# A change to a kernel

A Trainium2 kernel in raw Bass. Each change is traced through the code before it is run; then its result is given, and at the end why.

## The inputs

From the reference program:

~~~python
D_MODEL = 1024
BATCH = 1
SEQ = 1024
DEPTH = 1
ATT_HEADS = 8
ATT_HEAD_DIM = 64
ATT_WIDTH = ATT_HEADS * ATT_HEAD_DIM
Q_BLOCK = 128
FORGET_BIAS_CENTER = 2.0
GM_GROUPS = 4
GM_GROUP_DIM = 128
GM_WIDTH = GM_GROUPS * GM_GROUP_DIM
GM_CHUNK = 128
PEER_HEADS = 8
PEER_KEY_DIM = 256
PEER_HALF = PEER_KEY_DIM // 2
N_KEYS = 128
N_EXPERTS = N_KEYS * N_KEYS
PEER_TOPK = 16
PEER_TOK_BLOCK = 128
IN_COLS = 3 * ATT_WIDTH + ATT_HEADS + 2 * GM_WIDTH + 2 * D_MODEL
SPLIT_POINTS = (ATT_WIDTH, 2 * ATT_WIDTH, 3 * ATT_WIDTH, 3 * ATT_WIDTH + ATT_HEADS,
                3 * ATT_WIDTH + ATT_HEADS + 2 * GM_WIDTH,
                3 * ATT_WIDTH + ATT_HEADS + 2 * GM_WIDTH + D_MODEL)
EPS = 1e-6
kernel_name = "fox_gmlp_peer_adaln_hybrid"
_drawn_inputs = setup_inputs
def setup_inputs(seed: int = 0) -> dict:
    key = jax.random.key(seed)
    ks = jax.random.split(key, 20)
    nrm = jax.random.normal
    L, D = DEPTH, D_MODEL
    return {
        "x": nrm(ks[0], (BATCH, SEQ, D), jnp.float32),
        "c": nrm(ks[1], (BATCH, D), jnp.float32),
        "w_mod": nrm(ks[2], (L, D, 6 * D), jnp.float32) * (0.5 * D ** -0.5),
        "b_mod": nrm(ks[3], (L, 6 * D), jnp.float32) * 0.02,
        "norm1_g": 1.0 + 0.05 * nrm(ks[4], (L, D), jnp.float32),
        "w_in": nrm(ks[5], (L, D, IN_COLS), jnp.float32) * D ** -0.5,
        "b_forget": FORGET_BIAS_CENTER + 0.5 * nrm(ks[6], (L, ATT_HEADS), jnp.float32),
        "ln_v_g": 1.0 + 0.05 * nrm(ks[7], (L, GM_WIDTH), jnp.float32),
        "w_spatial": nrm(ks[8], (L, GM_GROUPS, GM_CHUNK, GM_CHUNK), jnp.float32) * GM_CHUNK ** -0.5,
        "b_spatial": 1.0 + 0.1 * nrm(ks[9], (L, GM_GROUPS, GM_CHUNK), jnp.float32),
        "w_branch_a": nrm(ks[10], (L, ATT_WIDTH, D), jnp.float32) * ATT_WIDTH ** -0.5,
        "w_branch_b": nrm(ks[11], (L, GM_WIDTH, D), jnp.float32) * GM_WIDTH ** -0.5,
        "w_out": nrm(ks[12], (L, D, D), jnp.float32) * D ** -0.5,
        "norm2_g": 1.0 + 0.05 * nrm(ks[13], (L, D), jnp.float32),
        "w_query": nrm(ks[14], (L, D, PEER_HEADS * PEER_KEY_DIM), jnp.float32) * D ** -0.5,
        "sub_keys": nrm(ks[15], (L, PEER_HEADS, 2, N_KEYS, PEER_HALF), jnp.float32) * PEER_HALF ** -0.5,
        "expert_u": nrm(ks[16], (L, N_EXPERTS, D), jnp.float32) * D ** -0.5,
        "expert_v": nrm(ks[17], (L, N_EXPERTS, D), jnp.float32) * PEER_HEADS ** -0.5,
        "final_g": 1.0 + 0.05 * nrm(ks[18], (D,), jnp.float32),
    }
def setup_inputs(seed=0):
    import zlib
    import numpy as np
    out = dict(_drawn_inputs(seed))
    spreads = {}
    factors = {'b_mod': 3.358,
     'norm1_g': 4.522,
     'b_forget': 2.716,
     'ln_v_g': 8.0,
     'b_spatial': 4.318,
     'norm2_g': 14.066}
    for name, (base, spread) in spreads.items():
        noise = np.random.default_rng([zlib.crc32(name.encode()), seed]).standard_normal(out[name].shape)
        drawn = base * np.exp(spread * noise) if base else spread * noise
        out[name] = __import__('jax').numpy.asarray(drawn.astype(out[name].dtype))
    for name, factor in factors.items():
        out[name] = (out[name] * factor).astype(out[name].dtype)
    return out
~~~

## The kernel

This version passes the check below. Parts that the changes do not touch are left out, as marked.

~~~python
from contextlib import ExitStack
import concourse.bass as bass
from concourse import mybir
F32 = mybir.dt.float32
F32R = mybir.dt.float32r
BF16 = mybir.dt.bfloat16
F16 = mybir.dt.float16
U32 = mybir.dt.uint32
ALU = mybir.AluOpType
ACT = mybir.ActivationFunctionType
AX = mybir.AxisListType
P = 128
D = 1024
SEQ = 1024
KD = D // P
TT = SEQ // P
HALF = 512
NH, DH = 8, 64
# ... lines 19 to 21 left out
PH, TOPK, NKEYS = 8, 16, 128
# ... lines 23 to 30 left out
GATHERED = 3
# ... lines 32 to 37 left out
RETRIEVE = "retrieve"
# ... lines 39 to 45 left out
        self.bank = [self.psum[:, n, :] for n in range(8)]
# ... lines 47 to 74 left out
    def at(self, name, kb, shape, dt=F32):
        return self.nc.alloc_sbuf_tensor_at(name, shape, dt, offset=BASE + int(kb * KB))
# ... lines 77 to 93 left out
class WeightRing:
    def __init__(self, core, tag, raw, hi, lo, cw=CW, free=4, lasting=False):
# ... lines 96 to 101 left out
        self.products = core.sem(f"{tag}_products", lasting)
        self.evicted = core.sem(f"{tag}_evicted", lasting)
    def load(self, sp, s, i, parts, ahead=False):
# ... lines 105 to 110 left out
    def split_hi(self, nc, act, s, i, unit, parts=1):
        act.wait_ge(self.loaded[s], (i + 1) * 16 * parts)
        act.wait_ge(self.products, unit + 1)
        nc.scalar.activation(self.halves[s].hi[:], self.raw[s][:], ACT.Copy).then_inc(self.hi_done[s], 1)
    def split_lo(self, unit_of, eng, s, i, unit):
        eng.wait_ge(self.hi_done[s], i + 2)
        eng.wait_ge(self.products, unit + 1)
# ... lines 118 to 122 left out
    def produced(self, unit):
        return unit + 1 + self.FREE + 1
    def channels_unit(self, nc, pe, bank, s, nb, x, half, unit, kbs=range(KD), xk=0):
# ... lines 126 to 131 left out
    def unit(self, nc, pe, out, unit, operands):
# ... lines 133 to 135 left out
        last.then_inc(self.products, 1)
# ... lines 137 to 148 left out
class Norm:
# ... lines 150 to 164 left out
        at = slice(half * TT // 2, (half + 1) * TT // 2)
        nc.scalar.activation(self.root[:, at], self.ss[:, at], ACT.Sqrt).then_inc(self.root_done, 1)
    def invert(self, nc, dve, half):
        at = slice(half * TT // 2, (half + 1) * TT // 2)
        dve.wait_ge(self.ss_done, half + 1)
        nc.vector.tensor_scalar(self.ss[:, at], self.ss[:, at], 1.0 / D, EPS, ALU.mult, ALU.add).then_inc(self.ms_done, 1)
        dve.wait_ge(self.root_done, half + 1)
        nc.vector.reciprocal(self.rstd[:, at], self.root[:, at]).then_inc(self.rstd_done, 1)
    def scale_by_scalar(self, nc, act, half):
        act.wait_ge(self.rstd_done, half + 1)
        for t in self.ACT_TILES[half]:
            nc.scalar.activation(self.xn[:, t, :], self.xs[:, t, :], ACT.Copy, scale=self.rstd[:, t:t + 1]).then_inc(self.by_act, 1)
# ... lines 177 to 183 left out
class Begin:
    def __init__(self, nc, core, t, ring, sk, w_query, sub_keys, h):
        self.nc, self.core, self.t, self.ring, self.sk, self.w_query, self.sub_keys, self.h = nc, core, t, ring, sk, w_query, sub_keys, h
# ... lines 187 to 193 left out
    def prime_tensor(self, pe):
        pe.sem_inc(self.ring.products, self.ring.FREE + 1)
# ... lines 196 to 211 left out
    def copy(self, act, n):
        act.wait_ge(self.sk_turned, n + 1)
        self.nc.scalar.activation(self.sk_t[:, 4 * n:4 * n + 4, :].rearrange("d a k -> d (a k)"), self.core.bank[2 + n % 2],
                                  ACT.Copy).then_inc(self.sc_copied, 1)
# ... lines 216 to 218 left out
class Middle:
    U = 8
    NC = D // CW
    def __init__(self, nc, core, t, x, w_a, w_b, w_out, y, yb_hi, yb_lo, m, h2, x2_dram, begin):
        self.nc, self.core, self.t, self.begin = nc, core, t, begin
# ... lines 224 to 240 left out
        self.products, self.evicted = core.sem("mg_products"), core.sem("mg_evicted")
# ... lines 242 to 275 left out
        at = self.out_columns(c) * CW
# ... lines 277 to 284 left out
    def sync(self, sp):
# ... lines 286 to 293 left out
        sp.wait_ge(self.products, self.U * self.NC)
        sp.dma_start(self.g1[:], self.t.gate_rows[0:1, :].to_broadcast([P, D])).then_inc(self.g_in, 16)
# ... lines 296 to 310 left out
    def split_hi(self, act, c):
        act.wait_ge(self.loaded[c % 2], (c // 2 + 1) * 32)
        if c >= 2:
            act.wait_ge(self.products, self.U * (c - 1))
        k = slice(0, KD if c else 4)
        self.nc.scalar.activation(self.halves[c % 2].hi[:, k], self.raw[c % 2][:, k], ACT.Copy).then_inc(self.hi_done, 1)
    def split_first_hi(self, act, weighed, done):
        act.wait_ge(self.loaded[0], 32)
        act.wait_ge(weighed, done)
        self.nc.scalar.activation(self.first.hi[:], self.raw[0][:, 4:8], ACT.Copy).then_inc(self.first_split, 1)
# ... lines 321 to 327 left out
    def split_lo(self, eng, unit_of, c):
        eng.wait_ge(self.hi_done, c + 1)
        if c >= 2:
            eng.wait_ge(self.products, self.U * (c - 1))
# ... lines 332 to 334 left out
    def split_out_hi(self, act, c):
        act.wait_ge(self.out_loaded[c % 2], (c // 2 + 1) * 16)
        act.wait_ge(self.products, self.U * (3 if c == 0 else 4))
        self.nc.scalar.activation(self.out_halves[c].hi[:], self.raw[c % 2][:], ACT.Copy).then_inc(self.out_hi, 1)
# ... lines 339 to 384 left out
    def weigh(self, dve, n):
        nc = self.nc
        c, b, half, side = self.units[n]
        to, k = slice(half * HALF, (half + 1) * HALF), 2 * half
        own, other = (4, 2 * b + half) if c == 0 else (k, k + 1)
        dve.wait_ge(self.products, n + 1)
# ... lines 391 to 402 left out
    def vector(self, dve):
# ... lines 404 to 415 left out
        def normed(tile):
            at = slice(tile, tile + 1)
            dve.wait_ge(self.squared, tile + 1)
            nc.vector.tensor_scalar(self.ss[:, at], self.ss[:, at], 1.0 / D, EPS, ALU.mult, ALU.add).then_inc(self.averaged, 1)
# ... lines 420 to 443 left out
        c, b, half, side = self.units[n]
# ... lines 445 to 456 left out
    def merge(self, pe, ops):
        for n, m, end, out, lhsT, rhs in ops:
            if n == 0 and m == 0:
                pe.wait_ge(self.first_split, 2)
            elif m == 0 and (n == 4 or n >= self.U and n % self.U == 0):
                pe.wait_ge(self.hi_done, n // self.U + 1)
                pe.wait_ge(self.lo_done, n // self.U + 1)
# ... lines 464 to 466 left out
            if m == end - 1:
                last.then_inc(self.products, 1)
    def tensor(self, pe):
# ... lines 470 to 482 left out
        for n, (c, tile) in enumerate(self.order):
            tokens = slice(tile * P, (tile + 1) * P)
            if n < 2 * self.NC:
# ... lines 486 to 488 left out
                pe.wait_ge(self.evicted, self.U * self.NC - 3 + (2, 0, 3, 1)[b])
# ... lines 490 to 518 left out
def front(nc, core, t, x, c_in, b_mod, norm1_g, norm2_g, ln_v_g, b_forget, norm, ring, ring_g, w_in, w_mod, w_spatial, b_spatial,
# ... lines 520 to 596 left out
        half = 1 - n // 4
# ... lines 598 to 601 left out
    with nc.Block() as block:
# ... lines 603 to 708 left out
        def _(dve):
# ... lines 710 to 826 left out
            def gating(n):
# ... lines 828 to 831 left out
                to = slice(half * HALF, (half + 1) * HALF)
# ... lines 833 to 867 left out
            def split_gate(n):
                if n == 0:
                    dve.wait_ge(ring.products, ring.produced(first[LAST] - 1))
# ... lines 871 to 879 left out
            def shift(u):
# ... lines 881 to 890 left out
                nc.vector.tensor_tensor_reduce(out=prob[u % 4][:, 0:n], in0=ps[:, 0:n], in1=decay[s][:, 0:n], scale=1.0,
# ... lines 892 to 896 left out
            def scale(u):
# ... lines 898 to 924 left out
            scale(0)
            scale(1)
            split_gate(1)
            for m in range(PAIRS):
# ... lines 929 to 935 left out
                scale(2 * m + 2)
# ... lines 937 to 940 left out
                scale(2 * m + 3)
# ... lines 942 to 966 left out
        @block.tensor
        def _(pe):
            pe.sem_inc(ring.products, ring.FREE + 1)
            pe.sem_inc(ring_g.products, ring_g.FREE + 1)
# ... lines 971 to 991 left out
            def scale_sums(part):
                pe.wait_ge(pr_multiplied, 2 * part + 2)
                for b in range(2):
                    last = nc.tensor.matmul(mod_at(part)[:, 6 + b:7 + b], pr_sum[:, HALF + b * P:HALF + (b + 1) * P], ones, start=True, stop=True)
# ... lines 996 to 1005 left out
            def first_slot(n):
                k, half = norm_units[n]
                tokens = slice(half * HALF, (half + 1) * HALF)
# ... lines 1009 to 1011 left out
                for nb in range(2):
# ... lines 1013 to 1015 left out
                    if k == KD - 1:
                        last.then_inc(ring.products, 1)
# ... lines 1018 to 1089 left out
            def gate_ops(g):
                n, half = g // 2, g % 2
                ops = [(w[:, kb, :], hh[:, kb, half * HALF:(half + 1) * HALF])
                       for w, hh in passes(ring_g.halves[n % 2], h) for kb in range(KD)]
                return [(g, m, len(ops), lhsT, rhs) for m, (lhsT, rhs) in enumerate(ops)]
            def gate(pe, ops):
                for g, m, end, lhsT, rhs in ops:
# ... lines 1097 to 1101 left out
                    if m == end - 1:
                        last.then_inc(ring_g.products, 1)
            def score(u):
# ... lines 1105 to 1111 left out
                for b in range(qt // 4 + 1):
                    n = min(HALF, (qt + 1) * P - b * HALF)
                    diagonal = b == qt // 4
                    for first_half, k_half in ((True, k_hi[s]), (False, k_lo[s])):
                        nc.tensor.matmul(core.bank[2 * (u % 2) + b][:, 0:n], q[s][:, qt * P:(qt + 1) * P],
                                         k_half[:, b * HALF:b * HALF + n], start=first_half, stop=not first_half and not diagonal)
# ... lines 1118 to 1195 left out
        @block.scalar
        def _(act):
# ... lines 1198 to 1211 left out
            def copy_row(part):
                act.wait_ge(row_product, part + 1)
                nc.scalar.activation(pr_row[0:1, part * CW:(part + 1) * CW], core.bank[7][0:1, 0:CW], ACT.Copy)
                act.drain().then_inc(row_done, 1)
            def affine(n):
# ... lines 1217 to 1219 left out
                if n >= 4:
                    act.wait_ge(norm.halved, n - 3)
                    nc.scalar.activation(h.hi[:, k, half * HALF:(half + 1) * HALF], src, ACT.Identity, bias=t.b1[:, k:k + 1],
                                         scale=t.a1[:, k:k + 1])
                nc.scalar.activation(norm.tmp[n % 4][:], src, ACT.Identity, bias=t.b1[:, k:k + 1],
                                     scale=t.a1[:, k:k + 1]).then_inc(norm.affine, 1)
# ... lines 1226 to 1251 left out
            for n, (kind, col, c, per) in enumerate(slots):
                if 0 < n < LAST:
                    ring.split_hi(nc, act, (n + 1) % 2, (n + 1) // 2, free_at(n + 1))
                elif n == LAST:
                    act.wait_ge(ring.products, ring.produced(first[LAST] - 1))
                    ring_g.split_hi(nc, act, 0, 0, 0)
                for j in range(per):
                    at = first[n] + j
                    act.wait_ge(ring.products, ring.produced(at))
# ... lines 1261 to 1263 left out
                    elif kind == "v":
                        ins = nc.scalar.activation(v[:, 4 * c:4 * c + 4, j, :], bank[:, 0:CW].rearrange("p (a d) -> p a d", a=4), ACT.Copy)
                    elif kind == "u":
                        ins = nc.scalar.activation(u_t[:, 2 * c + j % 2, (j // 2) * HALF:(j // 2 + 1) * HALF],
                                                   bank[:], ACT.Gelu_apprx_tanh)
                    elif kind == "f":
                        ins = nc.scalar.activation(z[0:NH, j * HALF:(j + 1) * HALF], bank[0:NH, :], ACT.Identity,
                                                   bias=t.b_forget[0:NH, 0:1])
                    else:
# ... lines 1273 to 1276 left out
                        nc.scalar.activation(staged_r[use % 2][:], bank[:], ACT.Copy).then_inc(qk_hi, 1)
# ... lines 1278 to 1282 left out
                if n == F + 1:
# ... lines 1284 to 1286 left out
                    nc.scalar.activation(e[0:NH, :], e[0:NH, :], ACT.Ln, bias=1.0).then_inc(ln_done, 1)
            def split_gate(n):
                ring_g.split_hi(nc, act, n % 2, n // 2, 2 * n - 1 if n >= 2 else 0)
            def evict_gate(r):
                act.wait_ge(ring_g.products, ring_g.produced(r))
# ... lines 1292 to 1294 left out
                nc.scalar.activation(staged[r % 2][:], core.bank[7], ACT.Copy).then_inc(ring_g.evicted, 1)
            def exp(u):
# ... lines 1297 to 1299 left out
                nc.scalar.activation(prob[u % 4][:, 0:n], prob[u % 4][:, 0:n], ACT.Exp, bias=neg[:, u % 4:u % 4 + 1],
                                     scale=DH ** -0.5, accum_out=total[:, u % 4:u % 4 + 1]).then_inc(exped, 1)
            def raise_weights(m, r):
# ... lines 1303 to 1305 left out
                nc.scalar.activation(weight_hi[c % 2][:, 0:n], core.bank[4 + c % 2][:, 0:n], ACT.Copy).then_inc(weight_raised, 1)
            def raise_v(hd):
# ... lines 1308 to 1315 left out
                nc.scalar.activation(v_halves[hd % 2][:, :, 0:DH], v[:, hd], ACT.Copy).then_inc(v_split, 1)
            def copy_rest(m):
                act.wait_ge(weighed, first_piece(m + 1))
                wait(act, folded, 2 * m)
                nc.scalar.activation(rest[:], core.bank[6][DH:2 * DH, m % 2 * 2 * P:(m % 2 + 1) * 2 * P], ACT.Copy).then_inc(folded, 1)
            def raise_y(n):
                cb, to = y_part(n)
                act.wait_ge(folded, 16 * cb + (12 if n == 3 else 16))
                nc.scalar.activation(y.hi[:, cb, to], y_t[:, cb, to], ACT.Copy).then_inc(y_hi, 1)
            act.wait_ge(gates_turned, 1)
            nc.scalar.activation(rows8[:], core.bank[4][0:KD, 0:2 * P].rearrange("k (g p) -> k g p", g=2),
                                 ACT.Copy).then_inc(rows_ready, 1)
# ... lines 1328 to 1368 left out
        @block.gpsimd
        def _(pool):
# ... lines 1371 to 1382 left out
            for use in range(2 * QK_USES):
# ... lines 1384 to 1386 left out
                pool.dma_start(t.qk_dram[0, rows_at, (j // 2) * HALF:(j // 2 + 1) * HALF], staged_r[use % 2][:].bitcast(F32)).then_inc(stored[use % 2], 16)
                pool.wait_ge(ring.evicted, first[QK + c] + j + 1 + ring.FREE)
                pool.dma_start(t.qk_dram[1, rows_at, (j // 2) * HALF:(j // 2 + 1) * HALF],
                               staged_r[2 + use % 2][:].bitcast(F32)).then_inc(stored[2 + use % 2], 16)
            for r in range(2 * GATE_SLOTS):
                pool.wait_ge(ring_g.evicted, r + 1 + ring_g.FREE)
                pool.dma_start(t.gate_dram[(r // 2) * P:(r // 2 + 1) * P, (r % 2) * HALF:(r % 2 + 1) * HALF],
# ... lines 1394 to 1403 stand in the diff
        self.u_columns = expert_u_t
        self.u_rows = expert_u[0].rearrange("(i j) d -> j i d", j=NKEYS)
        self.dram = core.dram("ahead_dram", [self.BLOCKS, P, 2, HD])
        self.un_in, self.stored = core.sems("ah_un_in", 2, True), core.sems("ah_stored", 2, True)
        self.turned, self.hi_out, self.left, self.lo_out, self.hidden, self.gelued = (
            core.sem(f"ah_{n}", True) for n in ("turned", "hi_out", "left", "lo_out", "hidden", "gelued"))
        self.raised, self.lowered = core.sem("ah_raised", RETRIEVE), core.sem("ah_lowered", RETRIEVE)
    def place_heads(self):
        at = self.core.at
        self.un = [at(f"ah_un_rt{m}", 136 + 4 * m, [P, KD, P]) for m in range(2)]
        self.g = [at(f"ah_g_rt{m}", kb, [P, HD]) for m, kb in enumerate((22.5, 196))]
# ... lines 1415 to 1423 stand in the diff
    def ut(self, ut, m, q):
        return ut[m][:, 4 * q:4 * q + 4, :]
    def block(self, n):
        return n * 8 + 7 if n < self.EVERY else (n - self.EXTRA) * 8 + 3
    def load_columns(self, sp, n, m):
        sp.wait_ge(self.hidden, n * 2 + 2)
        step, e = divmod(self.block(n), 2)
        sp.dma_start(self.un[m][:].rearrange("p k x -> p (k x)"), self.u_columns[step, :, e, :]).then_inc(self.un_in[m], 16)
    def raise_columns(self, act, n, m):
        act.wait_ge(self.un_in[m], n // 2 * 16 + 16)
        act.wait_ge(self.hidden, n * 2 + 2)
        self.nc.scalar.activation(self.ut_hi[m][:], self.un[m][:], ACT.Copy).then_inc(self.raised, 1)
    def lower_columns(self, eng, unit_of, n, m):
        eng.wait_ge(self.raised, n + 1)
        unit_of.tensor_tensor(self.ut_lo[m][:], self.un[m][:], self.ut_hi[m][:].bitcast(F32), ALU.subtract).then_inc(self.lowered, 1)
# ... lines 1439 to 1444 stand in the diff
    def turn(self, pe, n, m, pair):
        pe.wait_ge(self.un_in[m], pair * 16 + 16)
        for q in range(2):
            pe.wait_ge(self.lo_out, (n - self.HEADS) * 2 + (q + 1))
            for k in range(4):
                kb = 4 * q + k
                last = self.nc.tensor.matmul(self.turn_bank[q][:, k * P:(k + 1) * P], self.un[m][:, kb * P:(kb + 1) * P], self.t.ident[:],
                                             start=k == 0, stop=k == 3, is_transpose=True, skip_group_check=True)
            last.then_inc(self.turned, 1)
    def leave(self, pe, n, m):
        for q in range(2):
            pe.wait_ge(self.hi_out, (n - self.HEADS) * 2 + (q + 1))
            self.nc.tensor.matmul(self.turn_bank[q].rearrange("p (k n) -> p k n", k=4), self.t.minus[:], self.ut(self.ut_hi, m, q),
                                  start=False, stop=True, skip_group_check=True).then_inc(self.left, 1)
    def hide(self, pe, n, m, half):
        if n < self.HEADS:
            pe.wait_ge(self.lowered, n + 1)
        else:
            pe.wait_ge(self.lo_out, (n - self.HEADS) * 2 + 4)
# ... lines 1464 to 1469 left out
        last.then_inc(self.hidden, 1)
    def upper(self, act, n, m):
        for q in range(2):
            act.wait_ge(self.turned, (n - self.HEADS) * 2 + (q + 5))
            act.wait_ge(self.hidden, n * 2 + 2)
            self.nc.scalar.activation(self.ut(self.ut_hi, m, q), self.turn_bank[q].rearrange("p (k n) -> p k n", k=4),
                                      ACT.Copy).then_inc(self.hi_out, 1)
    def lower(self, act, n, m):
        for q in range(2):
            act.wait_ge(self.left, (n - self.HEADS) * 2 + (q + 1))
            self.nc.scalar.activation(self.ut(self.ut_lo, m, q), self.turn_bank[q].rearrange("p (k n) -> p k n", k=4),
                                      ACT.Copy).then_inc(self.lo_out, 1)
    def gelu(self, act, n, half, first=False):
        act.wait_ge(self.hidden, n * 2 + (half + 5))
# ... lines 1484 to 1486 left out
    def prime_tensor(self, pe):
        pe.sem_inc(self.turned, 4)
        pe.sem_inc(self.hidden, 4)
# ... lines 1490 to 1492 left out
def retrieve(nc, core, t, ring, begin, w_query, h, pick_i, pick_j, gate, ahead, h_rows):
# ... lines 1494 to 1500 left out
    hot = [hots[:, p * TT * TOPK:(p + 1) * TT * TOPK, :] for p in range(2)]
# ... lines 1502 to 1508 left out
    esum, einv = core.at("rt_esum", 202, [P, TT, PH]), core.at("rt_einv", 202.25, [P, TT * PH])
    lowest, spare = core.at("rt_lowest", 202.5, [P, TT]), core.at("rt_spare", 202.75, [P, 8])
    placed, apart, hot_done, picked = (core.sem(f"rt_{n}", lasting=RETRIEVE) for n in ("placed", "apart", "hot_done", "picked"))
# ... lines 1512 to 1518 left out
    h_turned, h_copied = (core.sem(f"rt_{n}", lasting=RETRIEVE) for n in ("h_turned", "h_copied"))
    U = 4
    JOBS, FIRST_JOB = ahead.IN_HEADS, ahead.FIRST
    with nc.Block() as block:
        @block.sync
        def _(sp):
# ... lines 1525 to 1530 left out
            query_weights(4)
            query_weights(5)
            for n in range(ahead.HEADS):
                if n + 2 < ahead.HEADS:
                    ahead.load_columns(sp, n + 2, n % 2)
                for half in range(2):
# ... lines 1537 to 1542 stand in the diff
        def _(pool):
            pool.sem_inc(ring.lo_done[1], 1)
            ring.split_lo(nc.gpsimd, pool, 1, 0, U)
            def decode(h, s):
                pl, (a, b) = place[:].rearrange("p t k -> p (t k)"), (ab[s][:, 0, :], ab[s][:, 1, :])
                pool.wait_ge(ranked, h + 1)
# ... lines 1549 to 1570 left out
                for p in range(2):
                    nc.gpsimd.tensor_tensor(hot[p], ab[s][:, p, :].unsqueeze(2).to_broadcast([P, TT * TOPK, TOPK]),
                                            t.iota16[:].unsqueeze(1).to_broadcast([P, TT * TOPK, TOPK]),
                                            ALU.subtract).then_inc(apart, 1)
                if h + 3 < PH:
                    ring.split_lo(nc.gpsimd, pool, (h + 3) % 2, (h + 3) // 2, (h + 3) * U)
                ahead.lower_columns(pool, nc.gpsimd, h + 1, (h + 1) % 2)
                for p in range(2):
                    hot4 = hot[p].rearrange("p (t k) a -> p t k a", t=TT)
                    pool.wait_ge(hot_done, h * 2 + (p + 1))
                    nc.gpsimd.tensor_tensor(hot4, hot4, top_f[s][:, :, p, :].unsqueeze(2).to_broadcast([P, TT, TOPK, TOPK]),
                                            ALU.mult).then_inc(picked, 1)
            ring.split_lo(nc.gpsimd, pool, 0, 1, 2 * U)
# ... lines 1584 to 1590 stand in the diff
            ahead.prime_tensor(pe)
            def units(d, half, j):
                ring.channels_unit(nc, pe, core.bank[j % 2], d % 2, j % 2, h, half, d * U + j)
            def scores(h, half):
                pe.wait_ge(q_copied, h * U + 2 * half + 2)
                for m in range(2 * half, 2 * half + 2):
                    pe.wait_ge(sc_copied, 4 + h * U + m - 1)
# ... lines 1598 to 1602 left out
            for d in range(PH):
# ... lines 1604 to 1617 left out
            def rows_by_token(n):
                tile, k0 = DENSE // P + n // 2, (n % 2) * 4
                if n < 2:
                    pe.wait_ge(sc_copied, 4 * PH + n + 3)
                else:
                    pe.wait_ge(h_copied, n - 1)
                for k in range(4):
                    for a, part in enumerate((h.lo, h.hi)):
                        last = nc.tensor.matmul(core.bank[4 + n % 2][:, k * P:(k + 1) * P],
                                                part[:, k0 + k, tile * P:(tile + 1) * P].bitcast(F32), t.ident[:], start=a == 0, stop=a == 1)
# ... lines 1628 to 1637 stand in the diff
            def exponentials(h):
                act.wait_ge(ranked, h + 1)
                nc.scalar.activation(lowest[:], best[:, :, 0], ACT.Copy, scale=-1.0)
                act.drain()
                for tt in range(TT):
                    ins = nc.scalar.activation(gate[:, tt, h * TOPK:(h + 1) * TOPK], best[:, tt, :], ACT.Exp,
                                               bias=lowest[:, tt:tt + 1], accum_out=esum[:, tt, h:h + 1])
# ... lines 1645 to 1654 stand in the diff
                act.drain().then_inc(q_copied, 1)
                act.sem_inc(ring.evicted, 1)
            def score(d, half):
                if d >= 2 and half == 0:
                    act.wait_ge(searched, d - 1)
                for m in range(2 * half, 2 * half + 2):
                    act.wait_ge(scored, d * U + m + 1)
                    nc.scalar.activation(sc[d % 2][:, 2 * m:2 * m + 2, :, :].rearrange("p t q k -> p (t q k)"), core.bank[4 + m % 2],
                                         ACT.Copy).then_inc(sc_copied, 1)
            def chunk(d, exps=None):
                n = d - FIRST_JOB
                job = 0 <= n < JOBS
                if 0 < d < PH - 1:
                    ring.split_hi(nc, act, (d + 1) % 2, (d + 1) // 2, d * U)
# ... lines 1669 to 1675 left out
                if exps is not None:
                    one_hot(exps)
# ... lines 1678 to 1684 left out
            nc.scalar.activation(t.minus[:], t.ident[:], ACT.Copy, scale=-1.0)
            chunk(1)
            for h in range(PH - 2):
                exponentials(h)
                chunk(h + 2, h)
            exponentials(PH - 2)
            for k in range(ahead.IN_TAIL):
# ... lines 1692 to 1706 stand in the diff
                for r in range(len(values)):
                    nc.vector.max(top[r][:, 0:8], values[r])
                dve.drain()
                for r in range(len(values)):
                    nc.vector.max_index(top_i[r][:, 0:8], top[r][:, 0:8], values[r])
                    ins = nc.vector.match_replace(rest[r], top[r][:, 0:8], values[r], LOWEST)
# ... lines 1713 to 1766 left out
            def conclude(h):
# ... lines 1768 to 1773 left out
                for p, pick in enumerate((pick_i, pick_j)):
                    nc.vector.tensor_reduce(pick[:, :, at], hot[p].rearrange("p (t k) a -> p t k a", t=TT)[:, :, :, 0:4], AX.X, ALU.add)
# ... lines 1776 to 1798 left out
            def normalise():
                dve.wait_ge(exped, PH)
# ... lines 1801 to 1803 left out
                nc.vector.tensor_tensor(gates, gates, einv[:].unsqueeze(2).to_broadcast([P, TT * PH, TOPK]), ALU.mult)
                dve.drain()
            LAST = PH - 1
            search(0, 0, parts=2)
            combine(0)
            for h in range(1, PH):
# ... lines 1810 to 1817 left out
class Scatter:
    G = 16
    def __init__(self, nc, core, t, ahead):
        self.nc, self.core, self.t, self.ahead = nc, core, t, ahead
        G, B = self.G, t.WB
        self.NG, self.GROUPS, self.TILES = B // G, DENSE // G, DENSE // B
        self.JOBS = ahead.BLOCKS - ahead.HEADS
# ... lines 1825 to 1837 left out
    GATE_SCALE = 2.0 ** 15
    def prepare(self, pick_i, pick_j, gate, g_row, g_gate):
        nc, core, t = self.nc, self.core, self.t
        turned, iota_done, rounded = core.sem("sc_turned"), core.sem("sc_iota_done"), core.sem("sc_rounded")
        left = core.psum[:, 4:6, :].rearrange("p b n -> p (b n)")
        with nc.Block() as block:
            @block.gpsimd
# ... lines 1845 to 1849 left out
            @block.tensor
# ... lines 1851 to 1856 left out
            @block.scalar
            def _(act):
                for a, dst in enumerate((self.it, self.jt)):
                    act.wait_ge(turned, a + 1)
                    nc.scalar.activation(dst[:], core.psum[:, 2 * a:2 * a + 2, :].rearrange("p b n -> p (b n)"), ACT.Copy)
                act.wait_ge(turned, 3)
                nc.scalar.activation(self.gp[0][:], left, ACT.Copy, scale=self.GATE_SCALE).then_inc(rounded, 1)
            @block.vector
            def _(dve):
                for g in range(GATHERED):
                    tile = TT - GATHERED + g
# ... lines 1868 to 1873 left out
    def job(self, k):
        n = self.ahead.HEADS + k
# ... lines 1876 to 1893 left out
        nc, ahead = self.nc, self.ahead
# ... lines 1895 to 1920 left out
    def scalar(self, act, then):
        ahead = self.ahead
        ahead.upper(act, *self.job(0))
        ahead.lower(act, *self.job(0))
        for g in range(self.GROUPS):
# ... lines 1926 to 1929 left out
            for q in range(self.G // 4):
                act.wait_ge(self.copied, 4 * g + q + 1)
                b0 = (g % self.NG) * self.G + q * 4
                self.nc.scalar.activation(self.w[s][:, :, b0:b0 + 4], self.core.bank[4 + q].rearrange("p (t j) -> p j t", t=4), ACT.Copy,
                                          scale=1.0 / self.GATE_SCALE).then_inc(self.evicted, 1)
# ... lines 1935 to 1945 left out
        eng.dma_start(self.t.w_dram[first:end, :, tile:tile + 1, :].rearrange("c j b n -> j c (b n)"),
                      self.w[tile % 2][:, 2 * first:2 * end, :].rearrange("p (c e) t -> p c (e t)", e=2)).then_inc(
                          done or self.stored[tile % 2], 16)
    def stored_first(self, eng):
        eng.wait_ge(self.stored[0], (self.TILES + 1) // 2 * 16)
        eng.wait_ge(self.stored[1], (self.TILES // 2 - 1) * 16)
# ... lines 1952 to 1958 stand in the diff
            if k < self.JOBS and g % 3 < 2:
                ahead.store(sp, self.job(k)[0], g % 3)
            if k + 3 < self.JOBS and g % 3 == 1:
                ahead.load(sp, *self.job(k + 3))
            if g % self.NG == self.NG - 1 and tile < self.TILES - 1:
# ... lines 1964 to 1969 left out
def experts(nc, core, t, expert_u, expert_u_t, expert_v, h, h_rows, acc, g_row, g_gate, ahead, scatter, end):
# ... lines 1971 to 1978 left out
    ROWS = 2 * GATHERED
    SLOTS = 2 * ROWS
    un = core.at("ex_un", 188, [P, 2, KD, P])
    vn = core.at("ex_vn", 164, [P, 4, HALF])
    vh = Halves(core, "ex_v", 172, 180, [P, 4, HALF])
# ... lines 1984 to 1993 left out
    u_row = [core.at(f"ex_u_row{k}", 140 + 4 * k, [P, D]) for k in range(3)]
    v_row = [core.at(f"ex_v_row{k}", 152 + 4 * k, [P, D]) for k in range(3)]
# ... lines 1996 to 1999 left out
    un_in, vn_in, w_in = core.sem("ex_un_in"), core.sem("ex_vn_in"), core.sems("ex_w_in", 2)
    u_row_in, v_row_in = core.sems("ex_u_row_in", 3), core.sems("ex_v_row_in", 3)
    u_hi, u_lo, v_hi, v_lo, hidden, gelued, weighed, c_hi, c_lo, summed, added = (
        core.sem(f"ex_{n}") for n in ("u_hi", "u_lo", "v_hi", "v_lo", "hidden", "gelued", "weighed", "c_hi", "c_lo",
# ... lines 2004 to 2008 left out
    LATE = NSTEP // PERIOD - 1 - ahead.EXTRA
# ... lines 2010 to 2045 left out
    def load_u(sp, i, j, first=False):
# ... lines 2047 to 2049 left out
        sp.dma_start(un[:, 0:n].rearrange("p e k x -> p (e k x)"),
                     expert_u_t[bass.ds(c, 1), :, 0:n, :].rearrange("c p e f -> p (c e f)")).then_inc(un_in, 16)
    def load_v(sp, i, j):
        sp.wait_ge(v_hi, i * PERIOD + (j + PRIME))
        sp.wait_ge(v_lo, i * PERIOD + (j + PRIME))
        sp.dma_start(vn[:], v_rows[:, bass.ds(i * (2 * PERIOD) + j // 2 * 4, 4), j % 2 * HALF:(j % 2 + 1) * HALF]).then_inc(vn_in, 16)
# ... lines 2056 to 2059 left out
    def load_pre(sp, i, second=False):
        sp.wait_ge(c_lo, i * (4 * PERIOD) + ((16 if second else 8) + PRIME))
        n = i + (ahead.EVERY - LATE) if second else i
        for half in range(2):
            sp.dma_start(pre[half][:], ahead.dram[bass.ds(n, 1), :, half, :].rearrange("a e t -> e (a t)")).then_inc(pre_in, 16)
    NI = NSTEP // PERIOD - 1
    ALL_HIDDEN = NI * PER - 2 * ahead.EXTRA + PER + PRIME
# ... lines 2067 to 2070 left out
    with nc.Block() as block:
        @block.sync
        def _(sp):
# ... lines 2074 to 2102 left out
            sp.wait_ge(hidden, ALL_HIDDEN)
            end.sync(sp)
        @block.gpsimd
# ... lines 2106 to 2136 left out
        @block.tensor
        def _(pe):
            late[0] = False
            pe.sem_inc(hidden, PRIME)
            pe.sem_inc(summed, PRIME)
            def hide(n, bank):
# ... lines 2143 to 2147 left out
                last.then_inc(hidden, 1)
# ... lines 2149 to 2165 left out
            at_end = [lambda e: h.hi[:, e // 2, e % 2 * HALF:(e % 2 + 1) * HALF], lambda e: h.lo[:, e // 2, e % 2 * HALF:(e % 2 + 1) * HALF]]
# ... lines 2167 to 2187 left out
            def among(g):
                if g > FIRST_TURN:
                    if g == FIRST_TURN + 1:
                        pe.wait_ge(ahead.lo_out, 2 * (ahead.BLOCKS - ahead.HEADS) + 2)
# ... lines 2192 to 2212 left out
        @block.scalar
        def _(act):
# ... lines 2215 to 2219 left out
            def split_u(i, j, e):
                if e == 0:
                    act.wait_ge(un_in, i * (PERIOD * 16) + (j * 16 + 16))
                if j == 0:
                    act.wait_ge(ahead.hidden, 2 * ahead.BLOCKS + 4)
                elif e == 0:
                    act.wait_ge(hidden, 2 + PRIME if j == 1 else before(i, j - 1, 2 + PRIME))
                else:
                    act.wait_ge(hidden, before(i, j, PRIME))
                nc.scalar.activation(ut_block(h.hi, e), un[:, e], ACT.Copy).then_inc(u_hi, 1)
            def split_v(c):
                act.wait_ge(vn_in, c * 16 + 16)
                act.wait_ge(summed, c * NU + PRIME)
                nc.scalar.activation(vh.hi[:], vn[:], ACT.Copy).then_inc(v_hi, 1)
            def split_last_v():
                act.wait_ge(vn_in, NSTEP * 16)
                act.wait_ge(hidden, ALL_HIDDEN)
                nc.scalar.activation(h.hi[:, 0:2, :], v_flat(vn), ACT.Copy).then_inc(v_hi, 1)
            def first_gelu(j, n):
                act.wait_ge(hidden, 4 * j + n + 1 + PRIME)
                nc.scalar.activation(x(j, n, True)[:], core.bank[n][:, 0:HD], ACT.Gelu_apprx_tanh).then_inc(gelued, 1)
            def upper(i, j, n, first=False):
                e, half = n // 2, n % 2
                act.wait_ge(weighed, i * (4 * PERIOD) + (4 * j + n + 1 + PRIME))
                nc.scalar.activation(c_hi_at[c_set(j)][e][:, half * HD:(half + 1) * HD], x(j, n, first)[:], ACT.Copy).then_inc(c_hi, 1)
            def upper_block(i, j, e):
# ... lines 2246 to 2250 left out
                nc.scalar.activation(c_hi_at[c_set(j)][e][:], act_block[:], ACT.Copy).then_inc(c_hi, 2)
            def gelu(i, j, banks):
                for n in range(4):
                    if n < units(j):
                        act.wait_ge(hidden, before(i, j, n + 1 + PRIME))
# ... lines 2256 to 2262 left out
            def gelu_dots(c, part):
# ... lines 2264 to 2267 left out
                for k in range(3 * part, 3 * part + 3):
                    last = nc.scalar.activation(coef[:, k:k + 1], gates[:, bass.ds(c * ROWS + k, 1)], ACT.Copy, scale=act_dot[:, k:k + 1])
                last.then_inc(dot_gelued, 1)
            def indices(c, s, n=2 * ROWS):
                nc.scalar.activation(row[s][:, 0:n], g_rows[:, bass.ds(c * ROWS, n)], ACT.Copy).then_inc(indexed, 1)
# ... lines 2273 to 2331 left out
        @block.vector
        def _(dve):
# ... lines 2334 to 2339 left out
            def split_u(i, j, e):
                dve.wait_ge(u_hi, blocks_before(i, j, e + 1 + PRIME))
                nc.vector.tensor_tensor(ut_block(h.lo, e), un[:, e], ut_block(h.hi, e).bitcast(F32), ALU.subtract).then_inc(u_lo, 1)
# ... lines 2343 to 2345 left out
            def row_dot(c, k):
                dve.wait_ge(u_row_in[k % 3], rows_in(c, k))
                nc.vector.tensor_tensor_reduce(out=u_row[k % 3][:], in0=u_row[k % 3][:], in1=h_rows[:, k % 3, :], scale=1.0,
# ... lines 2349 to 2393 left out
            def shares(i, j, banks, splitting=0, part=None):
                c = i * PERIOD + j
                def add(n):
                    to = acc[:, KEPT + n, j % 2 * HALF:(j % 2 + 1) * HALF]
# ... lines 2398 to 2478 left out
            def add_last(n):
                to = acc[:, KEPT + n, HALF:D]
# ... lines 2481 to 2483 left out
class Finish:
# ... lines 2485 to 2487 left out
    def __init__(self, nc, core, t, final_g, acc, out):
        self.nc, self.core, self.t, self.final_g, self.acc, self.out = nc, core, t, final_g, acc, out
        self.xs = [core.at(f"fi_xs{n}", kb, [P, size, D]) for n, (kb, size) in enumerate(((40, 6), (104, 2)))]
        self.g2, self.fg = core.at("fi_g2", 112, [P, D]), core.at("fi_fg", 116, [P, D])
        self.squares = core.at("fi_squares", 120, [P, D])
# ... lines 2493 to 2499 left out
    def sync(self, sp):
        sp.dma_start(self.g2[:], self.t.gate_rows[1:2, :].to_broadcast([P, D])).then_inc(self.g_in[0], 16)
# ... lines 2502 to 2505 left out
        sp.dma_start(self.fg[:], self.final_g.rearrange("(a d) -> a d", a=1).to_broadcast([P, D])).then_inc(self.g_in[1], 16)
# ... lines 2507 to 2510 left out
    def vector(self, dve, add_last):
# ... lines 2512 to 2521 left out
        def average(k):
            dve.wait_ge(self.squared, k + 1)
            nc.vector.tensor_scalar(self.ss[:, k:k + 1], self.ss[:, k:k + 1], 1.0 / D, EPS, ALU.mult, ALU.add).then_inc(self.averaged, 1)
# ... lines 2525 to 2540 left out
    def scalar(self, act):
        for k in range(TT + 1):
            if k < TT:
# ... lines 2544 to 2546 left out
                self.nc.scalar.activation(self.squares[:], self.x(k), ACT.Square, accum_out=self.ss[:, k:k + 1])
# ... lines 2548 to 2551 left out
def decoder_layer(nc, x, c, w_mod, b_mod, norm1_g, w_in, b_forget, ln_v_g, w_spatial, b_spatial, w_branch_a, w_branch_b,
          w_out, norm2_g, w_query, sub_keys, expert_u, expert_v, final_g, expert_u_t, out):
    with ExitStack() as ctx:
        core = Core(nc, ctx)
# ... lines 2556 to 2565 left out
        t.gate_rows = core.dram("gate_rows", [2, D])
        t.qk_dram, t.gate_dram = core.dram("qk_dram", [2, 2 * AW, SEQ]), core.dram("gate_dram", [2 * D, SEQ])
# ... lines 2568 to 2570 left out
        ring = WeightRing(core, "pj", (112, 120), (128, 136), (144, 152))
# ... lines 2572 to 2591 left out
        ahead = Ahead(nc, core, t, expert_u, expert_u_t, h2)
        ahead.place_heads()
        h_rows = core.at("h_rows", 128, [P, GATHERED, D])
# ... lines 2595 to 2625 left out
~~~

## The check

Each version is built for the chip and then run in the instruction-level simulator with its race detector on. The run must end, and the outputs must be finite and agree with the reference within bounds. A version can fail by a data race, a semaphore race, a deadlock, NaN or inf, wrong values, a read of memory that it has not written, or a refusal by the build. The simulator fills memory that was never written with NaN and refuses most reads of bytes that still belong to an earlier tile.

## Change 1, to the kernel above

~~~diff
--- before.py
+++ after.py
@@ -1394,10 +1394,10 @@
                                staged[r % 2][:]).then_inc(stored[r % 2], 16)
             middle.gpsimd(pool)
 class Ahead:
-    FIRST, IN_HEADS, IN_TAIL = 2, 6, 3
+    FIRST, IN_HEADS, IN_TAIL = 2, 6, 4
     HEADS = IN_HEADS + IN_TAIL
     EVERY = NKEYS // 8
-    EXTRA = 5
+    EXTRA = 6
     BLOCKS = EVERY + EXTRA
     def __init__(self, nc, core, t, expert_u, expert_u_t, h):
         self.nc, self.core, self.t, self.h = nc, core, t, h
@@ -1415,9 +1415,10 @@
         self.ut_hi = [at(f"ah_hi{m}", 88 + 4 * m, [P, KD, P], F32R) for m in range(2)]
         self.ut_lo = [at(f"ah_lo{m}", 136 + 4 * m, [P, KD, P], F32R) for m in range(2)]
         self.hide_bank = (self.core.bank[7], self.core.bank[2])
+        self.un_first = at("ah_un_first", 180, [P, D])
     def place_scatter(self):
         at = self.core.at
-        self.un = [at(f"ah_un_sc{m}", 180 + 4 * m, [P, D]) for m in range(2)]
+        self.un = [self.un_first, at("ah_un_sc", 184, [P, D])]
         self.g = [at(f"ah_g_sc{m}", 197 + 1.25 * m, [P, HD]) for m in range(2)]
         self.ut_hi, self.ut_lo = ([hh[:, :, DENSE + m * P:DENSE + (m + 1) * P] for m in range(2)] for hh in (self.h.hi, self.h.lo))
         self.turn_bank, self.hide_bank = self.core.bank[0:2], self.core.bank[2:4]
@@ -1439,6 +1440,10 @@
     def load(self, sp, n, m):
         sp.wait_ge(self.turned, (n - self.HEADS) * 2 + 2)
         sp.dma_start(self.un[m][:], self.u_rows[:, bass.ds(self.block(n), 1), :].rearrange("j a d -> j (a d)")).then_inc(self.un_in[m], 16)
+    def load_first(self, sp):
+        m = self.HEADS % 2
+        sp.wait_ge(self.hidden, (self.HEADS - 2) * 2 + 6)
+        sp.dma_start(self.un_first[:], self.u_rows[:, self.block(self.HEADS), :]).then_inc(self.un_in[m], 16)
     def store(self, sp, n, half):
         sp.wait_ge(self.gelued, n * 2 + (half + 3))
         sp.dma_start(self.dram[bass.ds(n, 1), :, half, :].rearrange("a e t -> e (a t)"), self.g[half][:]).then_inc(self.stored[half], 16)
@@ -1537,6 +1542,9 @@
                     ahead.store(sp, n, half)
                 if n + 6 < PH:
                     query_weights(n + 6)
+                if n == ahead.HEADS - 2:
+                    sp.wait_ge(ring.products, ring.produced((PH - 1) * U - 1))
+                    ahead.load_first(sp)
             for half in range(2):
                 sp.wait_ge(ahead.stored[half], ahead.HEADS * 16)
         @block.gpsimd
@@ -1584,7 +1592,8 @@
             ahead.lower_columns(pool, nc.gpsimd, 0, 0)
             for d in range(PH - 1):
                 decode(d, d % 2)
-            ahead.lower_columns(pool, nc.gpsimd, PH, PH % 2)
+            for n in range(PH, ahead.HEADS):
+                ahead.lower_columns(pool, nc.gpsimd, n, n % 2)
             core.clear_early(pool)
         @block.tensor
         def _(pe):
@@ -1628,10 +1637,12 @@
                 last.then_inc(h_turned, 1)
             for k in range(ahead.IN_TAIL):
                 n = JOBS + k
+                for r in range(2 * k, min(2 * k + 2, 4)):
+                    rows_by_token(r)
                 for half in range(2):
                     ahead.hide(pe, n, n % 2, half)
-                rows_by_token(2 * k)
-                rows_by_token(2 * k + 1)
+            rows_by_token(4)
+            rows_by_token(5)
         @block.scalar
         def _(act):
             ahead.prime_scalar(act)
@@ -1645,10 +1656,15 @@
                 ins.then_inc(exped, 1)
             def one_hot(h):
                 for p in range(2):
-                    act.wait_ge(apart, h * 2 + (p + 1))
-                    nc.scalar.activation(hot[p], hot[p], ACT.Square)
-                    act.drain()
-                    nc.scalar.activation(hot[p], hot[p], ACT.Relu, scale=-1.0, bias=1.0).then_inc(hot_done, 1)
+                    one_hot_side(h, p)
+            def one_hot_side(h, p):
+                act.wait_ge(apart, h * 2 + (p + 1))
+                nc.scalar.activation(hot[p], hot[p], ACT.Square)
+                act.drain()
+                nc.scalar.activation(hot[p], hot[p], ACT.Relu, scale=-1.0, bias=1.0).then_inc(hot_done, 1)
+            def copy_rows(n):
+                act.wait_ge(h_turned, n + 1)
+                nc.scalar.activation(h_rows[:, n // 2, (n % 2) * HALF:(n % 2 + 1) * HALF], core.bank[4 + n % 2], ACT.Copy).then_inc(h_copied, 1)
             def queries(d, j):
                 act.wait_ge(ring.products, ring.produced(d * U + j))
                 nc.scalar.activation(q[:, j % 2, j // 2 * HALF:(j // 2 + 1) * HALF], core.bank[j % 2], ACT.Copy)
@@ -1692,15 +1708,16 @@
                 job = JOBS + k
                 if k < ahead.IN_TAIL - 1:
                     ahead.raise_columns(act, job + 1, (job + 1) % 2)
-                if k == 0:
-                    one_hot(PH - 2)
+                for r in range(2 * k, min(2 * k + 2, 4)):
+                    copy_rows(r)
                 if k == ahead.IN_TAIL - 1:
                     exponentials(PH - 1)
                 for half in range(2):
                     ahead.gelu(act, job, half)
-                for n in range(2 * k, 2 * k + 2):
-                    act.wait_ge(h_turned, n + 1)
-                    nc.scalar.activation(h_rows[:, n // 2, (n % 2) * HALF:(n % 2 + 1) * HALF], core.bank[4 + n % 2], ACT.Copy).then_inc(h_copied, 1)
+                    if k == 0:
+                        one_hot_side(PH - 2, half)
+            copy_rows(4)
+            copy_rows(5)
         @block.vector
         def _(dve):
             def top16(values, rest, top, top_i, then=None):
@@ -1952,7 +1969,7 @@
         eng.wait_ge(self.first_stored, 16)
     def sync(self, sp, then):
         ahead = self.ahead
-        for k in range(3):
+        for k in range(1, 3):
             ahead.load(sp, *self.job(k))
         for g in range(self.GROUPS):
             tile, k = g // self.NG, g // 3
~~~

### Trace

1. The hunks in order.
   - Constants: `IN_TAIL` 3→4 and `EXTRA` 5→6, so HEADS 9→10 and BLOCKS 21→22.
   - Placement: `un_first`, [P, D] at 180 KiB, is placed with the heads. `un` in the scatter becomes `[un_first, ah_un_sc at 184]`.
   - `load_first`: a DMA into `un_first`, counted on `un_in[m]`.
   - SP in `retrieve`: after n == 8, a wait on `ring.products`, then `load_first`.
   - Pool: lowers n = 8 and 9 before `clear_early`.
   - PE: rows 0–3 go before `hide` in k = 0, 1; rows 4, 5 go after all.
   - ACT: `one_hot` is cut in sides, `copy_rows` is added, and the order matches PE.
   - `Scatter.sync`: loads start from k = 1.

2. Constants. `block(n)` for n < 16 is 8n+7. For n = 16..21 it is (n-6)*8+3, that is 83..123. Before it was 91..123 for 16..20.
   `LATE` loses one with `EXTRA`. If NSTEP/PERIOD is 16, as EVERY = 16 groups of eight blocks suggests, LATE is 9, and `n = i + (ahead.EVERY - LATE)` gives 16 at i = 9. Before it gave 16 at i = 10.
   Block 83 belongs to group 10, as 91 belonged to group 11, so the prefetch distance holds. `ALL_HIDDEN` uses EXTRA too. `JOBS = ahead.BLOCKS - ahead.HEADS` stays 12, so `lo_out`'s last wait of 26 keeps its meaning, and the DRAM buffer grows with BLOCKS. The expert loops that use LATE are left out.

3. Is head 9 loaded, raised and lowered once? `load_columns(sp, n + 2, n % 2)` runs for n+2 < 10, so n = 7 loads 9 into un[1] after `hidden >= 20`. The prime is 4, plus two for each of heads 0..7, so un[1]'s last user (7) is done.
   ACT raises 7, 8, 9 at k = 0, 1, 2; head 9 waits `un_in[1] >= 80`, its fifth load. Pool lowers 8 and 9 after decode(6) lowered 7. PE's `hide` waits `lowered >= 10` for head 9. Every count is met exactly.

4. Does the new order deadlock at k = 0? PE runs row 0 at `sc_copied >= 35` and row 1 at 36. These are the 4 earlier counts plus 32 scores, all made in ACT's chunks before the tail. Then hide(6) waits `lowered >= 7`, which decode(5) gave.
   ACT raises 7, takes `h_turned` 1 and 2, then gelu(6,0) at `hidden >= 17`, one side, gelu(6,1) at 18, the other side. The sides wait `apart` 13 and 14. Pool issues both before `lower_columns(7)` and before its `hot_done` waits, so no side waits on the other.
   DVE's concluding step for head 6 now waits, through the two sides, for PE's row turns 0 and 1 and hide(6), and none of these waits for that step. No cycle appears in the printed lines.

5. k = 1..3. Rows 2, 3 wait `h_copied >= 1, 2`, given at k = 0. They write banks 4 and 5 after those were read.
   ACT raises 8 at `hidden >= 18` (heads 0..6), copies rows 2, 3, then gelu(7). At k = 2 `range(4, 4)` is empty. At k = 3 exponentials(7) precedes gelu(9), as it preceded the last gelu before. Rows 4 and 5 wait `h_copied` 3 and 4, and ACT copies them last, at `h_turned` 5 and 6. Six increments each, none missing.

6. Do the earlier row copies land on live bytes? `h_rows` lies at 128–140 KiB, and `un_rt[0]`/`ut_lo[0]` lie at 136–140. Rows 0–3 fill 128–136 only. Row pair 4, 5 fills 136–140, and `h_turned >= 5` comes after hide(8), the last reader of `ut_lo[0]`. The Trainium skill's TensorE page states that MATMULs start and complete in program order, so that order holds. hide(9) uses 140–144. Keeping the third pair until the end is what makes this safe.

7. One-hot sides: Square, drain and Relu stay together for each p, and `hot_done` still rises p = 0 then p = 1. The gelu between the sides writes `g` and reads banks 7 and 2, which the sides do not touch.

8. `load_first`: m = 0, hence `un_first` is un[0]. Heads 0, 2, 4, 6, 8 put 80 on `un_in[0]`; this load makes 96.
   Could it meet raise(8)'s wait for 80? It waits `hidden >= 8*2+6 = 22`, that is heads 0..8 done, so that wait has passed. Job 0 is n = 10; with pair = n // 2 the turn waits 96. The `job` body is left out, but the same n // 2 gave 80 for n = 9 on un[1] after its four loads. `un_in` is lasting, so an unfinished DMA is still covered in the scatter by `turn`.
   The source `u_rows[:, 87, :]` is [128, D], matching [P, D]. un[0]'s next load, k = 2, waits `turned >= 6`, which needs job 0's turn.

9. Do 180–184 KiB belong to someone else at that moment? SP first waits `ring.products` for unit 27, the last of query chunk 6, which is slot 0. So a slot-0 buffer there would be finished with. The retrieve ring's addresses and `hots` are left out. The printed addresses in `retrieve` (22.5, 196, 202 and up, 128–144, 88–96) do not touch 180–184, and the scatter used 180–188 for the same purpose.

10. Is `ring.products` still readable at that wait? SP reaches it after storing head 8. Pool may by then be in `core.clear_early(pool)`, since lowering 9 needs only raise(9), issued at k = 2 before gelu(8). If that call cleared this semaphore, SP would wait for ever.
   What it clears is left out. Semaphores marked RETRIEVE such as `h_turned` are waited on after it, so those it must spare; whether this ring's carry a lasting mark is in left-out lines. The `lasting` argument of `WeightRing` exists for such use. Open, not shown to fail.

11. Scatter start: `range(1, 3)` skips only the load that `load_first` made. k = 1 waits `turned >= 4`, the prime, and writes 184–188. The dropped load's wait of 2 was met by the prime alone, so no needed order goes with it.

12. Forecast: the counts, parities and buffers in the printed lines agree. The riskiest access is the DMA into 180–184 during retrieval, closed by `sp.wait_ge(ring.products, ring.produced((PH - 1) * U - 1))`, with the early clear of step 10 as the leftover doubt. If it fails, a semaphore race or hang there is likeliest. A pass is expected.

Verdict before the run: it passes the check (chance of passing: 70 in 100).

### Result

The version passed the check. It also gave the right result on a Trainium2 chip.

## Why change 1 passed

A near version failed with a data race:

~~~text
RaceCondition: Single-core race (core 0)
WRITE(h_rows_8607) without proper synchronization with prior op WRITE(ah_lo0_8604) which is Pool instruction #207, but this WRITE is only synchronized with Pool instructions through #204.
Prior Instruction I-8958 :  PL TensorTensor wait:S[ah_raised]>=9 out=[dt.float32r@ah_lo0_8604_set:[[1024, 128], [1, 1024]]] in=[dt.float32@ah_un_rt0_8598_set:[[1024, 128], [1, 1024]], dt.float32@ah_hi0_8602_set:[[1024, 128], [1, 1024]]] op=AluOpType.subtract  update:S[ah_lowered]++1
[cut]
~~~

From that version to this one:

~~~diff
--- before.py
+++ after.py
@@ -1638,8 +1638,10 @@
             for k in range(ahead.IN_TAIL):
                 n = JOBS + k
-                for r in range(2 * k, min(2 * k + 2, 2 * GATHERED)):
+                for r in range(2 * k, min(2 * k + 2, 4)):
                     rows_by_token(r)
                 for half in range(2):
                     ahead.hide(pe, n, n % 2, half)
+            rows_by_token(4)
+            rows_by_token(5)
         @block.scalar
         def _(act):
@@ -1707,5 +1709,5 @@
                 if k < ahead.IN_TAIL - 1:
                     ahead.raise_columns(act, job + 1, (job + 1) % 2)
-                for r in range(2 * k, min(2 * k + 2, 2 * GATHERED)):
+                for r in range(2 * k, min(2 * k + 2, 4)):
                     copy_rows(r)
                 if k == ahead.IN_TAIL - 1:
@@ -1715,4 +1717,6 @@
                     if k == 0:
                         one_hot_side(PH - 2, half)
+            copy_rows(4)
+            copy_rows(5)
         @block.vector
         def _(dve):
~~~

The place that could most easily break is 136–140 KiB. `h_rows`, `[P, GATHERED, D]` at 128, covers 128–140, and its last 4 KiB, written by `copy_rows(4)` and `copy_rows(5)`, lie on `ah_lo0` (`ah_lo{m}` at `136 + 4 * m`). Pool writes `ah_lo0` for head 8, and PE's `hide` of head 8 (k = 2) reads it.

In this version the turns of rows 4 and 5 on PE and their copies on ACT follow the loops. `copy_rows(4)` waits `h_turned` 5, which PE gives after `hide` of head 8; that `hide` waited `lowered >= 9`. So Pool's write and PE's reads are over before the copy.

In the near version the bound `2 * GATHERED` is 6, so k = 2 turned rows 4 and 5 before `hide` of head 8. `h_turned` 5 then said nothing of that lowering. The message names exactly this: a write of `h_rows` against Pool's `ah_lo0` subtraction waiting `ah_raised` at 9 (n = 8), the write being ordered only through an earlier Pool instruction. The bound 4 and the two trailing calls, on PE and on ACT alike, are the whole difference.

The rule comes from the code's addresses and semaphores and from the message: overlapping bytes that one engine writes and another engine accesses need a semaphore path.

The trace in hindsight. Step 6 decided it: it placed the third row pair on 136–140 and tied its safety to `h_turned` following `hide` of head 8, the very order the near version lacked. Step 2 rested on left-out expert loops, step 8 on the left-out `job` body, step 9 on unprinted ring and `hots` addresses, and step 10 on the unprinted contents of `clear_early` and the ring's lasting mark. The pass settles these for the simulator: no race on 180–184, no hang at the `ring.products` wait. The right result on the chip agrees. Step 10's doubt was named as open, and the passing version does not show that fault.

To carry over. When a reordering moves a write to a buffer laid over another's bytes, find the semaphore the writer waits on and check that its increment comes after the last reader of the old bytes on the incrementing engine, and that this engine had by then waited for the other engines' writes and reads of them.
